# A change to a kernel

A Trainium2 kernel in raw Bass. Each change is traced through the code before it is run; then its result is given, and at the end why.

## The inputs

From the reference program:

~~~python
D_MODEL = 2048
BATCH = 1
SEQ = 256
DEPTH = 2
MIX_WIDTH = D_MODEL
RWKV_WIDTH = MIX_WIDTH // 2
RWKV_HEAD = 64
RWKV_HEADS = RWKV_WIDTH // RWKV_HEAD
DECAY_LORA = 64
ICLR_LORA = 64
VRES_LORA = 32
GATE_LORA = 128
ATTN_WIDTH = MIX_WIDTH - RWKV_WIDTH
ATTN_HEAD = 128
ATTN_HEADS = ATTN_WIDTH // ATTN_HEAD
MOBA_BLOCK = 256
MOBA_TOPK = 3
QUERY_CHUNK = 16
ROPE_THETA = 10000.0
D_FF = 4 * D_MODEL
NORM_EPS = 1e-6
LNX_EPS = 64e-5
N_SHIFT = 3 * RWKV_WIDTH + DECAY_LORA + ICLR_LORA + GATE_LORA
N_IN = N_SHIFT + 3 * ATTN_WIDTH
kernel_name = 'hybrid_rwkv7_moba_sandwich'
_drawn_inputs = setup_inputs
def setup_inputs(seed: int = 0) -> dict:
    key = jax.random.key(seed)
    ks = iter(jax.random.split(key, 32))
    nrm = lambda shape, scale: jax.random.normal(next(ks), shape, jnp.float32) * scale
    gain = lambda shape: 1.0 + nrm(shape, 0.05)
    unif = lambda shape: jax.random.uniform(next(ks), shape, jnp.float32)
    L, Lv, C = DEPTH, DEPTH - 1, RWKV_WIDTH
    return {
        'x': nrm((BATCH, SEQ, D_MODEL), 1.0),
        'norm_mix_pre': gain((L, D_MODEL)),
        'norm_mix_post': gain((L, D_MODEL)),
        'norm_mlp_pre': gain((L, D_MODEL)),
        'norm_mlp_post': gain((L, D_MODEL)),
        'w_in': nrm((L, D_MODEL, N_IN), D_MODEL ** -0.5),
        'w_in_vres': nrm((Lv, D_MODEL, VRES_LORA), D_MODEL ** -0.5),
        'shift_mu': unif((L, N_SHIFT)),
        'shift_mu_vres': unif((Lv, VRES_LORA)),
        'decay_w0': nrm((L, C), 0.5),
        'decay_w2': nrm((L, DECAY_LORA, C), 0.5 * DECAY_LORA ** -0.5),
        'iclr_a0': nrm((L, C), 0.5),
        'iclr_a2': nrm((L, ICLR_LORA, C), 0.5 * ICLR_LORA ** -0.5),
        'vres_v0': nrm((Lv, C), 0.5),
        'vres_v2': nrm((Lv, VRES_LORA, C), 0.5 * VRES_LORA ** -0.5),
        'gate_g2': nrm((L, GATE_LORA, C), GATE_LORA ** -0.5),
        'k_k': 0.85 + nrm((L, C), 0.05),
        'k_a': gain((L, C)),
        'r_k': nrm((L, RWKV_HEADS, RWKV_HEAD), 0.1),
        'lnx_gain': gain((L, C)),
        'lnx_bias': nrm((L, C), 0.01),
        'w_out': nrm((L, MIX_WIDTH, D_MODEL), MIX_WIDTH ** -0.5),
        'w_up': nrm((L, D_MODEL, D_FF), D_MODEL ** -0.5),
        'w_down': nrm((L, D_FF, D_MODEL), D_FF ** -0.5),
    }
def setup_inputs(seed=0):
    import zlib
    import numpy as np
    out = dict(_drawn_inputs(seed))
    spreads = {}
    factors = {'k_k': 4.206, 'lnx_bias': 5.364}
    for name, (base, spread) in spreads.items():
        noise = np.random.default_rng([zlib.crc32(name.encode()), seed]).standard_normal(out[name].shape)
        drawn = base * np.exp(spread * noise) if base else spread * noise
        out[name] = __import__('jax').numpy.asarray(drawn.astype(out[name].dtype))
    for name, factor in factors.items():
        out[name] = (out[name] * factor).astype(out[name].dtype)
    return out
~~~

## The kernel

This version passes the check below. Parts that the changes do not touch are left out, as marked.

~~~python
from contextlib import ExitStack
import numpy as np
import concourse.bass as bass
from concourse import mybir
F32 = mybir.dt.float32
F32R = mybir.dt.float32r
I8 = mybir.dt.uint8
ALU = mybir.AluOpType
ACT = mybir.ActivationFunctionType
AX = mybir.AxisListType
P = 128
SEQ = 256
D = 2048
DEPTH = 2
KT = D // P
C = 1024
HEAD = 64
PAIRS = C // P
# ... lines 19 to 21 left out
CHUNK = 64
NCH = SEQ // CHUNK
VRES = 32
DECAY_C = 0.5 * float(np.exp(-0.5))
SHIFT = DECAY_C * CHUNK
EPS = 1e-6
LNX_EPS = 64e-5
SCALE = P ** -0.5
LEVELS = 6
# ... lines 31 to 42 stand in the diff
    c[:, C_ID:C_ID + P] = row == col
    c[:, C_BLK:C_BLK + P] = row // HEAD == col // HEAD
    c[:, C_ONE:C_ONE + P] = 1
    same = row // CHUNK == col // CHUNK
    strict, incl = same & (row < col), same & (row <= col)
    c[:, C_GRAM:C_GRAM + 512] = np.concatenate([strict, incl, strict, incl], 1)
    tri = np.where(row <= col, 0, -1e30).T
    c[:, C_CAUS:C_CAUS + 384] = np.concatenate([tri, np.zeros((P, P)), tri], 1)
    half = P // 2
# ... lines 52 to 59 left out
    levels = np.zeros((P, LEVELS, 2, P // 2), np.float32)
# ... lines 61 to 66 left out
def trunk(nc, consts, levels, x, norm_mix_pre, norm_mix_post, norm_mlp_pre, norm_mlp_post, w_in, w_in_vres,
          shift_mu, shift_mu_vres, decay_w0, decay_w2, iclr_a0, iclr_a2, vres_v0, vres_v2,
          gate_g2, k_k, k_a, r_k, lnx_gain, lnx_bias, w_out, w_up, w_down, out):
    with ExitStack() as ctx:
        def sb(name, shape, dt=F32):
            return ctx.enter_context(nc.sbuf_tensor("b_" + name, shape, dt))
        def sem(name):
            return ctx.enter_context(nc.semaphore(name))
        bank = [ctx.enter_context(nc.psum_tensor(f"gemm_bank{i}", [P, 512], F32)) for i in range(4)]
        mb = [ctx.enter_context(nc.psum_tensor(f"mix_bank{i}", [P, 512], F32)) for i in range(4)]
# ... lines 77 to 79 left out
        xT = sb("xT", [P, KT, SEQ])
        hT = sb("hT", [P, KT, 2, SEQ], F32R)
        mT = sb("mT", [P, KT, 2, SEQ], F32R)
        yo = sb("yo", [P, KT, SEQ])
        xl = sb("xl", [P, 2, SEQ])
        vf = sb("vf", [P, PAIRS, SEQ])
        prm = sb("prm", [P, 3, P])
        drv = sb("drv", [P, DEPTH, NDRV])
        cst = sb("cst", [P, NCONST])
        lvl = sb("lvl", [P, LEVELS, 2, P // 2], I8)
        lact = sb("lact", [P, 3, SEQ])
        lw = sb("lw", [P, 3, P])
        zt = sb("zt", [P, 6, SEQ + 1])
        sh = sb("sh", [P, 3, SEQ])
# ... lines 94 to 102 left out
        AR = sb("AR", [P, 2, 2, P])
        ktl = sb("ktl", [P, 2, P])
        btl = sb("btl", [P, 2, P])
        tm = sb("tm", [P, 2, 3, P])
# ... lines 107 to 113 left out
        gs = sb("gs", [P, SEQ])
        small = sb("small", [P, 16])
        spare = sb("spare", [P, 1])
        qr = sb("qr", [P, 2, SEQ])
        xs = sb("xs", [P, 2, SEQ])
# ... lines 119 to 126 left out
        ident = cst[:, C_ID:C_ID + P]
        blk = cst[:, C_BLK:C_BLK + P]
        ones = cst[:, C_ONE:C_ONE + P]
# ... lines 130 to 132 left out
        hp = cst[:, C_SCAN:C_SCAN + NCH * (CHUNK + 1)]
        landed = [sem(f"slot{i}_landed") for i in range(ROUND)]
        hi_done = sem("hi_done")
        lo_done = sem("lo_done")
        slot_used = sem("slot_used")
        half_out = sem("half_out")
        tile_out = sem("tile_out")
# ... lines 140 to 152 stand in the diff
        l_diff, l_shift, l_tanh, l_ready = sem("l_diff"), sem("l_shift"), sem("l_tanh"), sem("l_ready")
        names = ["lw_in", "pair_done", "diffed", "shifted", "v_kept", "kk_sq", "lora_w", "lora_a", "lora_g", "lora_v",
                 "w_tanh", "a_tanh", "g_out", "v_tanh", "ld_ready", "cum_ready", "e_pos", "e_neg", "e_chunk",
                 "kf_ready", "k2_ready", "af_ready", "v_gate", "v_diff", "v_gated", "v_ready",
                 "t1_ready", "n2_sum", "n2_root", "n2_max", "n2_inv", "kk_ready", "b_ready", "scaled",
                 "bonus_sum", "bonus_ready", "turned", "tm_ready", "gram_sum", "gram_ready", "tt_reset",
                 "n_turned", "level_done", "x_sum", "x_out", "t_sum", "akv_sum", "akv_out", "r_sum", "r_out",
# ... lines 160 to 163 left out
        e = {n: sem("m_" + n) for n in names}
        start = {}
        k = t = 0
        for l in range(DEPTH):
            for name, slots, tiles in (("lora", 4, 2), ("vres", l and 1, l and 1), ("pairs", 96, 48),
                                       ("out", 32, 16), ("mlp", 256, 128)):
                start[l, name] = (k, t)
# ... lines 171 to 177 stand in the diff
            eng.wait_ge(const_in, 48)
            eng.wait_ge(semaphore, value)
        def blocks(ap, lv, odd):
# ... lines 181 to 186 left out
        def loop(eng, n, body):
            if n == 1:
                body(0)
            else:
                with eng.Fori(0, n) as i:
                    body(i)
        block = ctx.enter_context(nc.Block())
        @block.sync
        def _(sp):
            def fetch(k, d, parts):
                r = k % ROUND
                if not (isinstance(d, int) and k + 4 * d < ROUND):
                    sp.wait_ge(hi_done, k + 4 * d - ROUND + 1)
                    sp.wait_ge(lo_done, k + 4 * d - ROUND + 1)
                for a, b, src in parts:
                    sp.dma_start(raw[r][:, :, a:b], src).then_inc(landed[r], 32 // len(parts))
            def view(w):
                return w.rearrange("(kt p) n -> p kt n", p=P)
            def pair_group(l, k, d, i, g):
                w = view(w_in[l])
                a, b = ((0, C), (2 * C, N_SHIFT), (N_SHIFT + C, N_SHIFT + 2 * C))[g]
                for j in range(4):
# ... lines 209 to 225 stand in the diff
                    sp.wait_ge(lo_done, k - ROUND + 1)
                    r = k % ROUND
                    sp.dma_start(raw[r][:, :, :].rearrange("p a b -> p (a b)")[:, 0:KT * VRES]
# ... lines 229 to 241 left out
                for j, (g, s) in enumerate(OUT_ORDER):
                    r = (k + j) % ROUND
                    sp.wait_ge(hi_done, k + j - ROUND + 1)
                    sp.wait_ge(lo_done, k + j - ROUND + 1)
# ... lines 246 to 256 left out
                for q0, nq, last in runs(l):
                    def quarter(q):
                        qq = q + q0
# ... lines 260 to 271 left out
                    loop(sp, nq, quarter)
            sp.wait_ge(out_copied, 8)
            for u in range(2):
                sp.dma_start(out[0, P * u:P * u + P, :],
                             yo[:, 8 * u:8 * u + 8, :].rearrange("p a b -> p (a b)")).then_inc(stored, 16)
            sp.wait_ge(stored, 32)
# ... lines 278 to 284 stand in the diff
            pool.wait_ge(stage_clear, 1)
            for l in range(DEPTH):
                rows = [(MU, shift_mu[l], 26), (W0, decay_w0[l], 8), (A0, iclr_a0[l], 8), (KK, k_k[l], 8),
                        (KA, k_a[l], 8), (RK, r_k[l].rearrange("h d -> (h d)"), 8), (LG, lnx_gain[l], 8),
# ... lines 289 to 291 left out
                for at, src, n in rows:
                    pool.dma_start(stage[at:at + n, l, :], src.rearrange("(a b) -> a b", b=P)).then_inc(prm_in, 16)
# ... lines 294 to 303 stand in the diff
                pool.dma_start(lw[64:128, 0, :], iclr_a2[l][:, cols]).then_inc(e["lw_in"], 16)
                pool.dma_start(lw[:, 1, :], gate_g2[l][:, cols]).then_inc(e["lw_in"], 16)
# ... lines 306 to 308 left out
            pool.wait_ge(const_in, 48)
            def unit(l, i, n, tiles, after):
                pool.wait_ge(tile_out, tiles - 2)
                pool.wait_ge(e["x_free"], n + 1)
# ... lines 313 to 315 left out
                pool.wait_ge(e["pair_done"], n + 1)
                pool.wait_ge(tile_out, tiles)
# ... lines 318 to 320 left out
                if l:
                    pool.wait_ge(e["lora_v"], n + 1 - PAIRS)
                after()
                for a in range(4):
                    for b in range(2):
                        nc.gpsimd.tensor_copy(TT[:, a, b, :], ident).then_inc(e["tt_reset"], 1)
# ... lines 327 to 340 stand in the diff
            def tick(k, d, j, act, kt, b0, first, last):
                r = k % ROUND
# ... lines 343 to 355 left out
            def group(k, d, tiles, act, b0, made=None):
                if not (isinstance(tiles, int) and tiles <= 0):
                    pe.wait_ge(tile_out, tiles)
# ... lines 359 to 362 left out
            def pair_ticks(a, b, k, d, tiles):
                for x in range(a, b):
                    g, kt = x // KT, x % KT
                    if kt == 0:
                        pe.wait_ge(tile_out, tiles + 2 * (g == 2))
                    tick(k + x // SK, d, x % SK, hT, kt, (2, 0, 2)[g], kt == 0, kt == KT - 1)
            def last_ticks(a, b, k, tiles):
                for x in range(a, b):
                    if x < KT:
                        pair_ticks(x, x + 1, k, 0, tiles)
                        continue
                    g, s = OUT_ORDER[(x - KT) // SK]
# ... lines 375 to 402 stand in the diff
            def mixer(l, i, n, tiles, fill, more=True):
                V = n + 1
                pe.wait_ge(e["pair_done"], V)
# ... lines 406 to 410 left out
                mm(mb[0][:, 0:SEQ], lw[0:64, 0, :], lact[0:64, 0, :], start=True, stop=True).then_inc(e["lora_w"], 1)
                mm(mb[1][:, 0:SEQ], lw[64:P, 0, :], lact[64:P, 0, :], start=True, stop=True).then_inc(e["lora_a"], 1)
                mm(mb[2][:, 0:SEQ], lw[:, 1, :], lact[:, 1, :], start=True, stop=True).then_inc(e["lora_g"], 1)
# ... lines 414 to 418 left out
                if l:
                    pe.wait_ge(e["v_tanh"], V - PAIRS)
                mm(mb[3][:, SEQ:2 * SEQ], blk, t1[:, :], start=True, stop=True).then_inc(e["bonus_sum"], 1)
# ... lines 422 to 424 left out
                if l:
                    pe.wait_ge(e["v_ready"], V - PAIRS)
# ... lines 427 to 451 left out
                for unit in range(4):
                    h, u = unit // 2, unit % 2
                    at = P * u + HEAD * h
# ... lines 455 to 457 left out
                for lv in range(1, LEVELS):
                    for w in range(2):
# ... lines 460 to 462 left out
                        for unit in (2 * w, 2 * w + 1):
                            at = HEAD * (unit % 2)
# ... lines 465 to 468 left out
                    for w in range(2):
                        pe.wait_ge(e["x_out"], 2 * (LEVELS - 1) * n + 2 * lv - 1 + w)
                        for unit in (2 * w, 2 * w + 1):
                            at = HEAD * (unit % 2)
# ... lines 473 to 480 left out
                for c in range(NCH):
# ... lines 482 to 505 left out
                    if c % 2:
                        for h in range(2):
                            hs = slice(HEAD * h, HEAD * h + HEAD)
                            at = P * u + HEAD * h
# ... lines 510 to 535 left out
                mm(mb[1][:, P:2 * P], vt[:, 1, :], pt[:, 2 * P:3 * P], start=False, stop=True).then_inc(e["o_sum"], 1)
# ... lines 537 to 539 left out
                pe.wait_ge(e["y_norm"], V)
                for u in range(2):
                    m = turned(mb[0][:, P * u:P * u + P], yn[:, u, :], ident)
                m.then_inc(e["y_turned"], 1)
# ... lines 544 to 553 stand in the diff
                    pe.wait_ge(tile_out, t)
                    pe.wait_ge(hi_done, k + 1)
                    pe.wait_ge(lo_done, k + 1)
                    for kt in range(KT):
                        cols = slice(VRES * kt, VRES * kt + P)
# ... lines 559 to 568 left out
                def filler(ticks, end):
                    at = [0]
# ... lines 571 to 574 left out
                if l:
                    pe.wait_ge(e["pair_done"], PAIRS + 1)
# ... lines 577 to 580 left out
                mixer(l, PAIRS - 1, PAIRS * l + PAIRS - 1, t + 46, filler(
                    lambda a, b: last_ticks(a, b, k + 92, t + 46), 40), False)
                pe.wait_ge(e["pair_done"], PAIRS * (l + 1) + 1)
                last_ticks(40, 48, k + 92, t + 46)
                k, t = start[l, "out"]
                def turn(i):
# ... lines 587 to 597 stand in the diff
                        qq = q + q0
                        def up_turn(i):
                            for g in range(2):
                                group(k + 4 * g, qq * 16 + i * 2, t + 2 * g - 2 + qq * 32 + i * 4, hT, 2 * g,
                                      None if g else KT * (2 * l + 1))
                        loop(pe, 4, up_turn)
                        wait_alone(pe, tile_out, t + 16 + qq * 32)
                        def down_turn(i):
                            for g in range(2):
                                group(k + 32 + 4 * g, qq * 16 + i * 2, t + 16 + 2 * g - 2 + qq * 32 + i * 4, mT,
# ... lines 608 to 617 stand in the diff
                    u, tile = b8 // 4, 4 * (b8 % 4) + j
                    m = turned(bk[:, P * j:P * j + P], xT[:, tile, P * u:P * u + P], ident)
                m.then_inc(out_turned, 1)
        @block.scalar
        def _(act):
            f = nc.scalar.activation
            def hi(k, d=0):
                if isinstance(d, int) and k + 4 * d >= N_SLOTS:
                    return
                r = k % ROUND
                act.wait_ge(landed[r], 32 * (k // ROUND + 1) + 32 * d)
                if not (isinstance(d, int) and k + 4 * d < ROUND):
                    act.wait_ge(slot_used, k + 4 * d - ROUND + 1)
                f(whi[r][:, :], raw[r][:, :, :].rearrange("p a b -> p (a b)"), ACT.Copy).then_inc(hi_done, 1)
            def halves(k, d, tiles, b0, n=2):
                act.wait_ge(slot_used, k + 4 * d + 1)
                if not (isinstance(tiles, int) and tiles <= 0):
                    act.wait_ge(tile_out, tiles)
                for b in range(n):
                    f(xl[:, b, :], bank[b0 + b][:, SEQ:2 * SEQ], ACT.Copy).then_inc(half_out, 1)
            def group(k, d, tiles, b0):
# ... lines 639 to 666 stand in the diff
            def mixer(l, i, n, tiles, step, finish, more=True):
                V = n + 1
                half = lambda c: drv[:, l, bass.ds(c + i, 1)]
                finish(-1)
                act.wait_ge(e["lora_w"], V)
                f(eN[:, :, :].rearrange("p a b -> p (a b)"), mb[0][:, 0:SEQ], ACT.Tanh, bias=half(HALF),
                  scale=0.5).then_inc(e["w_tanh"], 1)
                act.wait_ge(e["lora_a"], V)
                f(ta[:, :], mb[1][:, 0:SEQ], ACT.Tanh, bias=half(HALF + 8), scale=0.5).then_inc(e["a_tanh"], 1)
                if l:
                    act.wait_ge(e["lora_v"], V - PAIRS)
                    f(kf[:, :], mb[3][:, 0:SEQ], ACT.Tanh, bias=half(HALF + 16), scale=0.5).then_inc(e["v_tanh"], 1)
# ... lines 679 to 681 left out
                f(eC[:, :], cs[:, :, CHUNK], ACT.Exp).then_inc(e["e_chunk"], 1)
                step(0)
                act.wait_ge(e["lora_g"], V)
                f(gs[:, :], mb[2][:, 0:SEQ], ACT.Copy).then_inc(e["g_out"], 1)
                step(1)
                for u in range(2):
                    act.wait_ge(e["turned"], 2 * n + u + 1)
# ... lines 689 to 730 left out
                f(ysq[:, :, :], yn[:, :, :], ACT.Square).then_inc(e["y_sq"], 1)
                act.wait_ge(e["y_var"], V)
                f(small[:, 4:8], small[:, 4:8], ACT.Sqrt, bias=col_lnx, scale=1.0 / HEAD).then_inc(e["y_root"], 1)
# ... lines 734 to 737 left out
                act.wait_ge(e["o_sum"], V)
                f(mT[:, bass.ds(PAIRS + i, 1), 0, :], mb[1][:, 0:256].unsqueeze(1), ACT.Copy).then_inc(e["o_hi"], 1)
                step(10)
# ... lines 741 to 754 stand in the diff
                group(k, 0, t, 2 * (1 - l))
                if l:
                    k, t = start[l, "vres"]
                    hi(k + LEAD)
# ... lines 759 to 776 left out
                mixer(l, PAIRS - 1, PAIRS * l + PAIRS - 1, t + 46,
                      lambda j: hi(k + 92 + j + LEAD) if j < 10 else None, finish, False)
                k, t = start[l, "out"]
# ... lines 780 to 791 stand in the diff
                    def quarter(q):
                        qq = q + q0
                        def up_turn(i):
                            for g in range(2):
                                T = t + 2 * g + qq * 32 + i * 4
                                group(k + 4 * g, qq * 16 + i * 2, T, 2 * g)
                                for b in range(2):
                                    act.wait_ge(up_relu, 64 * l + 2 * g + b + 1 + qq * 16 + i * 4)
                                    f(mT[:, bass.ds(i * 4 + 2 * g + b, 1), 0, :],
                                      AR[:, b, :, :].rearrange("p a b -> p (a b)").unsqueeze(1),
                                      ACT.Copy).then_inc(up_hi, 1)
                        loop(act, 4, up_turn)
# ... lines 804 to 816 stand in the diff
            flat = lambda ap: ap.rearrange("p a b -> p (a b)")
            def lo(k, d=0):
                if isinstance(d, int) and k + 4 * d >= N_SLOTS:
# ... lines 820 to 822 left out
                tt(wlo[r][:, :], flat(raw[r][:, :, :]), whi[r][:, :].bitcast(F32), ALU.subtract).then_inc(lo_done, 1)
            def sums(tiles, b0, dest, n=2):
                for b in range(n):
                    dve.wait_ge(half_out, tiles + b + 1)
                    tt(dest(b), bank[b0 + b][:, 0:SEQ], xl[:, b, :], ALU.add).then_inc(tile_out, 1)
# ... lines 828 to 830 left out
            def x_norm(m, l, gain):
# ... lines 832 to 834 left out
                def rest(j):
                    dve.wait_ge(h_hi, KT * m + j + 1)
                    tt(hT[:, j, 1, :], yo[:, j, :], hT[:, j, 0, :].bitcast(F32), ALU.subtract).then_inc(h_ready, 1)
                for j in range(KT):
                    stt(yo[:, j, :], xT[:, j, :], gain(j), t1[:, :], ALU.mult, ALU.mult).then_inc(h_f, 1)
# ... lines 840 to 843 left out
            def y_norm(m, gain):
                dve.wait_ge(root_y, m + 1)
# ... lines 846 to 861 stand in the diff
                    dve.wait_ge(e["diffed"], 3 * n + m + 1)
                    stt(sh[:, j, :], dsh[:, j, :], col(MU + PAIRS * j), zt[:, j, 1:], ALU.mult,
                        ALU.add).then_inc(e["shifted"], 1)
                dve.wait_ge(e["shifted"], 3 * n + 1)
                stt(rn[:, :], sh[:, 1, :], drv[:, l, bass.ds(KK2 + i, 1)], sh[:, 1, :], ALU.mult,
                    ALU.mult).then_inc(e["kk_sq"], 1)
            def mixer(l, i, n, tiles, step, finish, more=True):
# ... lines 869 to 872 left out
                ts(rn[:, :], rn[:, :], 1e-12, None, ALU.max).then_inc(e["n2_max"], 1)
# ... lines 874 to 877 left out
                ts(ldc[:, :, 1:], eN[:, :, :], -DECAY_C, -DECAY_C, ALU.mult, ALU.add).then_inc(e["ld_ready"], 1)
                dve.wait_ge(e["ld_ready"], V)
                nc.vector.tensor_tensor_scan(flat(cs[:, :, :]), hp, flat(ldc[:, :, :]), 0.0, ALU.mult,
                                             ALU.add).then_inc(e["cum_ready"], 1)
                dve.wait_ge(tile_out, tiles)
                dve.wait_ge(e["diffed"], 3 * n + 3)
                stt(sh[:, 2, :], dsh[:, 2, :], col(MU + PAIRS * 2), zt[:, 2, 1:], ALU.mult,
                    ALU.add).then_inc(e["shifted"], 1)
# ... lines 886 to 909 left out
                half = lambda j: AR[:, :, j, :].rearrange("p u (c t) -> p u c t", t=CHUNK)
# ... lines 911 to 1020 left out
                tt(y4, ys, wide(small[:, 0:4]), ALU.subtract).then_inc(e["y_cen"], 1)
                dve.wait_ge(e["y_sq"], V)
                nc.vector.tensor_reduce(small[:, 4:8], flat(ysq[:, :, :]).rearrange("p (a b) -> p a b", b=HEAD),
                                        AX.X, ALU.add).then_inc(e["y_var"], 1)
                dve.wait_ge(e["y_root"], V)
                nc.vector.reciprocal(small[:, 4:8], small[:, 4:8]).then_inc(e["y_rinv"], 1)
                dve.wait_ge(e["y_rinv"], V)
                tt(y4, y4, wide(small[:, 4:8]), ALU.mult).then_inc(e["y_norm"], 1)
# ... lines 1029 to 1036 left out
                tt(yf[:, :], mb[0][:, 0:SEQ], gs[:, :], ALU.mult).then_inc(e["y_scaled"], 1)
                dve.wait_ge(e["y_scaled"], V)
                tt(yf[:, :], yf[:, :], t1[:, :], ALU.add).then_inc(e["y_gated"], 1)
                step(11)
                if l == 0:
                    dve.wait_ge(e["v_kept"], V)
# ... lines 1043 to 1071 stand in the diff
                splits(k, 0)
                sums(t, 2 * (1 - l), lambda b: zt[:, 3 + b, 1:])
                if l:
# ... lines 1075 to 1080 stand in the diff
                    rows = slice(0, P if j < 2 else VRES)
                    tt(lact[rows, j, :], zt[rows, 3 + j, 0:SEQ], zt[rows, 3 + j, 1:], ALU.subtract).then_inc(l_diff, 1)
                    dve.wait_ge(l_diff, 2 * l + j + 1)
                    mu = prm[rows, l, MU + 24 + j:MU + 25 + j]
                    stt(lact[rows, j, :], lact[rows, j, :], mu, zt[rows, 3 + j, 1:], ALU.mult,
                        ALU.add).then_inc(l_shift, 1)
                dve.wait_ge(l_tanh, 2 * l + 2)
                ts(lact[:, 1, :], lact[:, 1, :], 0.5, 0.5, ALU.mult, ALU.add).then_inc(l_ready, 1)
                k, t = start[l, "pairs"]
                def place(g):
# ... lines 1091 to 1118 left out
                for q0, nq, last in runs(l):
                    def quarter(q):
                        qq = q + q0
                        def up_turn(i):
                            for g in range(2):
# ... lines 1124 to 1133 left out
                                for b in range(2):
                                    dve.wait_ge(up_hi, M + b + 1)
                                    at = bass.ds(i * 4 + 2 * g + b, 1)
# ... lines 1137 to 1139 left out
                        def down_turn(i):
                            for g in range(2):
# ... lines 1142 to 1148 left out
                                for b in range(2):
                                    dve.wait_ge(down_sum, M + b + 1)
                                    at = bass.ds(i * 4 + 2 * g + b, 1)
# ... lines 1152 to 1159 left out
            for b8 in range(8):
                dve.wait_ge(out_turned, b8 + 1)
                u, tile = b8 // 4, 4 * (b8 % 4)
                at = (16 * u + tile) * P
# ... lines 1164 to 1167 left out
def kernel(**inputs):
# ... lines 1169 to 1171 left out
    consts, levels = shape_constants()
# ... lines 1173 to 1181 left out
~~~

## The check

Each version is built for the chip and then run in the instruction-level simulator with its race detector on. The run must end, and the outputs must be finite and agree with the reference within bounds. A version can fail by a data race, a semaphore race, a deadlock, NaN or inf, wrong values, a read of memory that it has not written, or a refusal by the build. The simulator fills memory that was never written with NaN and refuses most reads of bytes that still belong to an earlier tile.

## Change 1, to the kernel above

~~~diff
--- before.py
+++ after.py
@@ -31,12 +31,14 @@
 ROUND = 4
 SK = 4
 LEAD = 3
+POOL_TILES = tuple(j for j in range(KT) if j % 3)
 OUT_TILES = ((0, 1, 2, 3), (8, 9, 10, 11), (4, 5, 12, 13), (6, 7, 14, 15))
 OUT_ORDER = ((0, 0), (0, 1), (0, 2), (1, 0), (1, 1), (1, 2), (0, 3), (1, 3))
 MU, MU_V, W0, A0, V0, KK, KA, RK, LG, LB, NPRM = 0, 26, 27, 35, 43, 51, 59, 67, 75, 83, 91
 HALF, HKA, OMKA, NKK, KK2, NDRV = 0, 24, 32, 40, 48, 56
-C_ID, C_BLK, C_ONE, C_GRAM, C_CAUS, C_COS, C_SIN, C_SCAN, C_COL = 0, 128, 256, 384, 896, 1280, 1536, 1792, 2052
-NCONST = C_COL + 4
+C_ID, C_BLK, C_ONE, C_COL, C_GRAM, C_CAUS, C_COS, C_SIN, C_SCAN = 0, 128, 256, 384, 388, 900, 1284, 1540, 1796
+NCONST = C_SCAN + NCH * (CHUNK + 1)
+NFIRST = C_GRAM
 def shape_constants():
     c = np.zeros((P, NCONST), np.float32)
     row, col = np.arange(P)[:, None], np.arange(P)[None, :]
@@ -140,13 +142,16 @@
         up_sum = sem("up_sum")
         up_relu = sem("up_relu")
         up_hi = sem("up_hi")
-        const_in, x_in, prm_in = sem("const_in"), sem("x_in"), sem("prm_in")
+        first_in, const_in, gain_in, prm_in = sem("first_in"), sem("const_in"), sem("gain_in"), sem("prm_in")
+        x_in = [sem("x_in_lower"), sem("x_in_upper")]
         stage_clear, lvl_ready = sem("stage_clear"), sem("lvl_ready")
         clears = sem("clears")
+        gain_turned, gain_ready = sem("gain_turned"), sem("gain_ready")
         prm_turned, prm_ready, drv_ready = sem("prm_turned"), sem("prm_ready"), sem("drv_ready")
         x_turned, x_ready = sem("x_turned"), sem("x_ready")
         sq_y, sum_y, root_y, inv_y = sem("sq_y"), sem("sum_y"), sem("root_y"), sem("inv_y")
-        used_y, scaled_y, step_y, down_sum = sem("used_y"), sem("scaled_y"), sem("step_y"), sem("down_sum")
+        acc_clear, used_y, scaled_y, down_sum = sem("acc_clear"), sem("used_y"), sem("scaled_y"), sem("down_sum")
+        step_y = [sem("step_y_vector"), sem("step_y_pool")]
         sq_x, sum_x, root_x, inv_x, used_x = sem("sq_x"), sem("sum_x"), sem("root_x"), sem("inv_x"), sem("used_x")
         h_f, h_hi, h_ready = sem("h_f"), sem("h_hi"), sem("h_ready")
         out_turned, out_copied, stored = sem("out_turned"), sem("out_copied"), sem("stored")
@@ -171,7 +176,10 @@
                 k, t = k + slots, t + tiles
         N_SLOTS = k
         def runs(l):
-            return [(0, 4, False)] if l < DEPTH - 1 else [(0, 3, False), (3, 1, True)]
+            return [(0, 3, False), (3, 1, True)]
+        def taken(m, j, who):
+            mine = [len(POOL_TILES), KT - len(POOL_TILES)][1 - who]
+            return mine * m + sum((a in POOL_TILES) == bool(who) for a in range(j + 1))
         def wait_alone(eng, semaphore, value):
             if not isinstance(value, int):
                 value = eng.snap(eng.to_reg(value))
@@ -209,17 +217,27 @@
                     kts = slice(SK * j, SK * j + SK)
                     fetch(k + j, d, [(0, P, w[:, kts, bass.ds(a + i * P, P)]),
                                      (P, 2 * P, w[:, kts, bass.ds(b + i * P, P)])])
-            sp.dma_start(yo[:, 0:8, :].rearrange("p a b -> p (a b)"), x[0, 0:P, :]).then_inc(x_in, 16)
-            sp.dma_start(yo[:, 8:16, :].rearrange("p a b -> p (a b)"), x[0, P:2 * P, :]).then_inc(x_in, 16)
-            sp.dma_start(cst[:, :], consts).then_inc(const_in, 16)
-            for place, a, b in ((qr, 0, 4), (xs, 4, LEVELS)):
-                sp.dma_start(place[:, :, :].rearrange("p a b -> p (a b)")[:, 0:P * (b - a)],
-                             levels[:, P * a:P * b]).then_inc(const_in, 16)
+            sp.dma_start(cst[:, 0:NFIRST], consts[:, 0:NFIRST]).then_inc(first_in, 16)
+            yx = yo[:, :, :].rearrange("p a b -> p (a b)").rearrange("p (u f) -> p u f", u=2)
+            for a in range(2):
+                half = slice(a * D // 2, (a + 1) * D // 2)
+                sp.dma_start(yx[:, :, half],
+                             x[0].rearrange("(u p) f -> p u f", p=P)[:, :, half]).then_inc(x_in[a], 16)
+            for j, g in enumerate((norm_mix_pre, norm_mix_post, norm_mlp_pre, norm_mlp_post)):
+                sp.dma_start(tm[32 * j:32 * j + 32, 0, 2, :],
+                             g.rearrange("l (a b) -> (l a) b", b=P)).then_inc(gain_in, 16)
+            def late_constants():
+                sp.dma_start(cst[:, NFIRST:], consts[:, NFIRST:]).then_inc(const_in, 16)
+                for place, a, b in ((qr, 0, 4), (xs, 4, LEVELS)):
+                    sp.dma_start(place[:, :, :].rearrange("p a b -> p (a b)")[:, 0:P * (b - a)],
+                                 levels[:, P * a:P * b]).then_inc(const_in, 16)
             for l in range(DEPTH):
                 w = view(w_in[l])
                 k, t = start[l, "lora"]
                 for j in range(4):
                     fetch(k + j, 0, [(0, 256, w[:, SK * j:SK * j + SK, 3 * C:3 * C + 256])])
+                if l == 0:
+                    late_constants()
                 if l:
                     k, t = start[l, "vres"]
                     sp.wait_ge(hi_done, k - ROUND + 1)
@@ -278,7 +296,7 @@
         @block.gpsimd
         def _(pool):
             stage = tm[:, :, :, :].rearrange("p a b c -> p (a b) c")
-            nc.gpsimd.memset(stage[:, 0:3, :], 0.0).then_inc(stage_clear, 1)
+            nc.gpsimd.memset(stage[:, 0:2, :], 0.0).then_inc(stage_clear, 1)
             nc.gpsimd.memset(zt[:, :, 0:1], 0.0).then_inc(clears, 1)
             nc.gpsimd.memset(ldc[:, :, 0:1], 0.0).then_inc(e["x_free"], 1)
             nc.gpsimd.memset(St[:, 0, :], 0.0).then_inc(e["pair_done"], 1)
@@ -294,10 +312,6 @@
                 if l:
                     pool.dma_start(stage[MU_V:MU_V + 1, l, 0:VRES],
                                    shift_mu_vres[l - 1:l, :]).then_inc(prm_in, 16)
-                for j, g in enumerate((norm_mix_pre, norm_mix_post, norm_mlp_pre, norm_mlp_post)):
-                    at = 64 * l + 16 * j
-                    pool.dma_start(stage[at:at + 16, 2, :],
-                                   g[l].rearrange("(a b) -> a b", b=P)).then_inc(prm_in, 16)
             def pair_weights(l, i):
                 cols = bass.ds(i * P, P)
                 pool.dma_start(lw[0:64, 0, :], decay_w2[l][:, cols]).then_inc(e["lw_in"], 16)
@@ -327,14 +341,35 @@
                 if l == 0:
                     pool.wait_ge(e["shifted"], 3 * n + 3)
                     nc.gpsimd.tensor_copy(vf[:, bass.ds(i, 1), :], sh[:, 2:3, :]).then_inc(e["v_kept"], 1)
+            def square_sum(m, a, i):
+                for j in range(4):
+                    J = KT * m + a + j + i * 4
+                    pool.wait_ge(sq_y, J + 1)
+                    if a + j or not isinstance(i, int):
+                        pool.wait_ge(used_y, J)
+                    nc.gpsimd.tensor_tensor(gs[:, :], gs[:, :], zt[:, j, 1:], ALU.add).then_inc(used_y, 1)
+            def take_in(m):
+                for j in POOL_TILES:
+                    pool.wait_ge(scaled_y, KT * m + j + 1)
+                    nc.gpsimd.tensor_tensor(xT[:, j, :], xT[:, j, :], yo[:, j, :], ALU.add).then_inc(step_y[1], 1)
             for l in range(DEPTH):
                 k, t = start[l, "pairs"]
                 loop(pool, PAIRS - 1, lambda i: unit(l, i, PAIRS * l + i, t + 4 + i * 6,
                                                      lambda: pair_weights(l, i + 1)))
                 unit(l, PAIRS - 1, PAIRS * l + PAIRS - 1, t + 6 * PAIRS - 2,
                      lambda: pair_weights(l + 1, 0) if l < DEPTH - 1 else None)
+                pool.wait_ge(e["pair_done"], PAIRS * (l + 1) + 1)
+                nc.gpsimd.memset(gs[:, :], 0.0).then_inc(acc_clear, 1)
+                pool.wait_ge(acc_clear, 2 * l + 1)
+                square_sum(2 * l, 0, 0)
+                loop(pool, 3, lambda i: square_sum(2 * l, 4, i))
+                take_in(2 * l)
                 pool.wait_ge(h_ready, KT * (2 * l + 2))
                 nc.gpsimd.memset(yof, 0.0).then_inc(clears, 1)
+                nc.gpsimd.memset(gs[:, :], 0.0).then_inc(acc_clear, 1)
+                pool.wait_ge(acc_clear, 2 * l + 2)
+                loop(pool, 4, lambda i: square_sum(2 * l + 1, 0, i))
+                take_in(2 * l + 1)
         @block.tensor
         def _(pe):
             mm, turned = nc.tensor.matmul, nc.tensor.transpose
@@ -375,28 +410,27 @@
                     if x in (16, 28):
                         pe.wait_ge(tile_out, tiles + 2 * g)
                     tick(k + x // SK, 0, x % SK, mT, OUT_TILES[s][x % SK], 2 * g, x in (16, 28), x in (43, 47))
-            def pre_norm(m, squares):
+            def x_sum(m):
                 for j in range(KT):
-                    pe.wait_ge(squares, KT * m + j + 1)
-                    mm(mb[0][:, 0:SEQ], ones, sh[:, j % 3, :], start=j == 0,
-                       stop=j == KT - 1).then_inc(used_x if squares is sq_x else used_y, 1)
-            pe.wait_ge(prm_in, 16 * (8 + 8 + 2 + 8))
-            pe.wait_ge(const_in, 48)
-            stage = tm[:, :, :, :].rearrange("p a b c -> p (a b) c")
-            for j in range(3):
-                m = turned(mb[3][:, P * j:P * j + P], stage[:, j, :], ident)
-            m.then_inc(prm_turned, 1)
-            pe.wait_ge(x_in, 32)
+                    pe.wait_ge(sq_x, KT * m + j + 1)
+                    mm(mb[0][:, 0:SEQ], ones, sh[:, j % 3, :], start=j == 0, stop=j == KT - 1).then_inc(used_x, 1)
+            def y_sum(m):
+                pe.wait_ge(used_y, KT * (m + 1))
+                mm(mb[0][:, 0:SEQ], ones, gs[:, :], start=True, stop=True).then_inc(sum_y, 1)
+            pe.wait_ge(first_in, 16)
             yx = yof.rearrange("p (u f) -> p u f", u=2)
             for b8 in range(8):
                 bk = (bank + mb)[b8]
-                if b8 == 7:
-                    pe.wait_ge(prm_ready, 1)
+                pe.wait_ge(x_in[b8 // 4], 16)
                 for q in range(2):
                     for u in range(2):
                         j = 2 * b8 + q
                         m = turned(bk[:, 256 * q + P * u:256 * q + P * u + P], yx[:, u, P * j:P * j + P], ident)
                 m.then_inc(x_turned, 1)
+            stage = tm[:, :, :, :].rearrange("p a b c -> p (a b) c")
+            pe.wait_ge(gain_in, 64)
+            pe.wait_ge(x_ready, 8)
+            turned(mb[1][:, 0:P], stage[:, 2, :], ident).then_inc(gain_turned, 1)
             def key_norms(n):
                 pe.wait_ge(e["kk_sq"], n + 1)
                 mm(mb[0][:, SEQ:2 * SEQ], blk, rn[:, :], start=True, stop=True).then_inc(e["n2_sum"], 1)
@@ -544,10 +578,14 @@
                 fill(100)
             for l in range(DEPTH):
                 if l == 0:
-                    pe.wait_ge(x_ready, 8)
-                    pre_norm(0, sq_x)
+                    x_sum(0)
                 k, t = start[l, "lora"]
                 group(k, 0, t, hT, 2 * (1 - l), KT * 2 * l)
+                if l == 0:
+                    pe.wait_ge(prm_in, 16 * (8 + 8 + 2))
+                    for j in range(2):
+                        m = turned(mb[2][:, P * j:P * j + P], stage[:, j, :], ident)
+                    m.then_inc(prm_turned, 1)
                 if l:
                     k, t = start[l, "vres"]
                     r = k % ROUND
@@ -587,11 +625,9 @@
                     for g in range(2):
                         group(k + 8 + 4 * g, i * 2, t + 2 + 2 * g + i * 4, mT, 2 * g)
                 loop(pe, 3, turn)
-                def norms(m):
-                    pre_norm(m, sq_y)
-                    pe.wait_ge(root_y, m + 1)
-                norms(2 * l)
-                pre_norm(2 * l + 1, sq_x)
+                y_sum(2 * l)
+                pe.wait_ge(root_y, 2 * l + 1)
+                x_sum(2 * l + 1)
                 k, t = start[l, "mlp"]
                 for q0, nq, last in runs(l):
                     def quarter(q):
@@ -608,10 +644,12 @@
                                       2 * g)
                         loop(pe, 4, down_turn)
                     loop(pe, nq, quarter)
-                norms(2 * l + 1)
+                y_sum(2 * l + 1)
                 if l < DEPTH - 1:
-                    pre_norm(2 * l + 2, sq_x)
-            pe.wait_ge(step_y, KT * 2 * DEPTH)
+                    pe.wait_ge(root_y, 2 * l + 2)
+                    x_sum(2 * l + 2)
+            for who in range(2):
+                pe.wait_ge(step_y[who], taken(2 * DEPTH - 1, KT - 1, who))
             for b8 in range(8):
                 bk = (bank + mb)[b8]
                 for j in range(4):
@@ -639,28 +677,34 @@
                 for j in range(4):
                     hi(k + LEAD + j, d)
                 halves(k + 3, d, tiles, b0)
-            def squares(m, src, sem_in, n_in, sem_out, used):
+            def x_squares(m, waits, between={}):
                 for j in range(KT):
-                    act.wait_ge(sem_in, n_in + j + 1)
+                    for semaphore, value in waits(j):
+                        act.wait_ge(semaphore, value)
                     if KT * m + j >= 3:
-                        act.wait_ge(used, KT * m + j - 2)
-                    f(sh[:, j % 3, :], src[:, j, :], ACT.Square).then_inc(sem_out, 1)
+                        act.wait_ge(used_x, KT * m + j - 2)
+                    f(sh[:, j % 3, :], xT[:, j, :], ACT.Square).then_inc(sq_x, 1)
+                    if j in between:
+                        hi(between[j])
+            def y_squares(m, a, i, t):
+                act.wait_ge(tile_out, t)
+                for b in range(2):
+                    J = KT * m + a + b + i * 4
+                    if not isinstance(J, int) or J >= 4:
+                        act.wait_ge(used_y, J - 3)
+                    f(zt[:, (a + b) % 4, 1:], yo[:, bass.ds(i * 4 + a + b, 1), :].rearrange("p a b -> p (a b)"),
+                      ACT.Square).then_inc(sq_y, 1)
             def x_norm(m):
                 act.wait_ge(used_x, KT * (m + 1))
                 f(t1[:, :], mb[0][:, 0:SEQ], ACT.Sqrt, bias=col_eps, scale=1.0 / D).then_inc(root_x, 1)
                 for j in range(KT):
                     act.wait_ge(h_f, KT * m + j + 1)
                     f(hT[:, j, 0, :], yo[:, j, :], ACT.Copy).then_inc(h_hi, 1)
-            def y_norm(m, tiles):
-                act.wait_ge(tile_out, tiles)
-                for j in range(KT):
-                    if KT * m + j >= 3:
-                        act.wait_ge(used_y, KT * m + j - 2)
-                    if j < 3:
-                        act.wait_ge(used_x, KT * (m + 1))
-                    f(sh[:, j % 3, :], yo[:, j, :], ACT.Square).then_inc(sq_y, 1)
-                act.wait_ge(used_y, KT * (m + 1))
+            def y_root(m):
+                act.wait_ge(sum_y, m + 1)
                 f(rn[:, :], mb[0][:, 0:SEQ], ACT.Sqrt, bias=col_eps, scale=1.0 / D).then_inc(root_y, 1)
+                if m < 2 * DEPTH - 1:
+                    x_squares(m + 1, lambda j: [(step_y[int(j in POOL_TILES)], taken(m, j, int(j in POOL_TILES)))])
             def key_norms(n):
                 act.wait_ge(e["n2_sum"], n + 1)
                 f(rn[:, :], mb[0][:, SEQ:2 * SEQ], ACT.Sqrt).then_inc(e["n2_root"], 1)
@@ -741,14 +785,8 @@
                 step(11)
                 act.wait_ge(e["y_gated"], V)
                 f(mT[:, bass.ds(i, 1), 0, :], yf[:, :].unsqueeze(1), ACT.Copy).then_inc(e["y_hi"], 1)
-            act.wait_ge(const_in, 48)
-            for j in range(LEAD):
-                hi(j)
-            for j in range(KT):
-                act.wait_ge(x_ready, j // 2 + 1)
-                if j >= 3:
-                    act.wait_ge(used_x, j - 2)
-                f(sh[:, j % 3, :], xT[:, j, :], ACT.Square).then_inc(sq_x, 1)
+            act.wait_ge(first_in, 16)
+            x_squares(0, lambda j: [(x_ready, j // 2 + 1)], {7: 0, 11: 1, 15: 2})
             for l in range(DEPTH):
                 x_norm(2 * l)
                 k, t = start[l, "lora"]
@@ -780,12 +818,14 @@
                 for g in range(2):
                     hi(k + 6 + g + LEAD)
                     halves(k + 6 + g, 0, t + 2 * g, 2 * g)
+                    act.wait_ge(e["pair_done"], PAIRS * (l + 1) + 1)
+                    y_squares(2 * l, 2 * g, 0, t + 2 * g + 2)
                 def turn(i):
                     for g in range(2):
                         group(k + 8 + 4 * g, i * 2, t + 4 + 2 * g + i * 4, 2 * g)
+                        y_squares(2 * l, 4 + 2 * g, i, t + 6 + 2 * g + i * 4)
                 loop(act, 3, turn)
-                y_norm(2 * l, t + KT)
-                squares(2 * l + 1, xT, step_y, KT * 2 * l, sq_x, used_x)
+                y_root(2 * l)
                 x_norm(2 * l + 1)
                 k, t = start[l, "mlp"]
                 for q0, nq, last in runs(l):
@@ -804,13 +844,13 @@
                         def down_turn(i):
                             for g in range(2):
                                 group(k + 32 + 4 * g, qq * 16 + i * 2, t + 16 + 2 * g + qq * 32 + i * 4, 2 * g)
+                                if last:
+                                    y_squares(2 * l + 1, 2 * g, i, t + 18 + 2 * g + qq * 32 + i * 4)
                         loop(act, 3 if last else 4, down_turn)
                         if last:
                             down_turn(3)
                     loop(act, nq, quarter)
-                y_norm(2 * l + 1, t + 8 * KT)
-                if l < DEPTH - 1:
-                    squares(2 * l + 2, xT, step_y, KT * (2 * l + 1), sq_x, used_x)
+                y_root(2 * l + 1)
         @block.vector
         def _(dve):
             tt, ts, stt = nc.vector.tensor_tensor, nc.vector.tensor_scalar, nc.vector.scalar_tensor_tensor
@@ -846,16 +886,18 @@
                 nc.vector.reciprocal(rn[:, :], rn[:, :]).then_inc(inv_y, 1)
                 dve.wait_ge(inv_y, m + 1)
                 def add(j):
-                    dve.wait_ge(scaled_y, KT * m + j + 1)
-                    tt(xT[:, j, :], xT[:, j, :], yo[:, j, :], ALU.add).then_inc(step_y, 1)
+                    if j not in POOL_TILES:
+                        dve.wait_ge(scaled_y, KT * m + j + 1)
+                        tt(xT[:, j, :], xT[:, j, :], yo[:, j, :], ALU.add).then_inc(step_y[0], 1)
                 for j in range(KT):
                     stt(yo[:, j, :], yo[:, j, :], gain(j), rn[:, :], ALU.mult, ALU.mult).then_inc(scaled_y, 1)
                     if j:
                         add(j - 1)
                 add(KT - 1)
-                dve.wait_ge(step_y, KT * (m + 1))
+                for who in range(2):
+                    dve.wait_ge(step_y[who], taken(m, KT - 1, who))
             def gain(l, which):
-                return lambda j: prm[:, 2, 64 * l + 16 * which + j:64 * l + 16 * which + j + 1]
+                return lambda j: prm[:, 2, 32 * which + 16 * l + j:32 * which + 16 * l + j + 1]
             def key_norms(l, i, n):
                 col = lambda c: prm[:, l, bass.ds(c + i, 1)]
                 for m, j in enumerate((1, 0)):
@@ -1043,29 +1085,34 @@
                 dve.wait_ge(e["y_hi"], V)
                 tt(mT[:, bass.ds(i, 1), 1, :], yf[:, :].unsqueeze(1), mT[:, bass.ds(i, 1), 0, :].bitcast(F32),
                    ALU.subtract).then_inc(e["pair_done"], 1)
-            dve.wait_ge(const_in, 48)
-            for place, a, b in ((qr, 0, 4), (xs, 4, LEVELS)):
-                nc.vector.tensor_copy(lvl[:, a:b, :, :].rearrange("p a b c -> p (a b c)"),
-                                      flat(place[:, :, :])[:, 0:P * (b - a)]).then_inc(lvl_ready, 1)
-            dve.wait_ge(lvl_ready, 2)
-            dve.wait_ge(prm_turned, 1)
-            nc.vector.tensor_copy(flat(prm[:, :, :]), mb[3][:, 0:384]).then_inc(prm_ready, 1)
-            dve.wait_ge(prm_ready, 1)
-            for l in range(DEPTH):
-                pl = lambda c, n=8: prm[:, l, c:c + n]
-                ts(drv[:, l, HALF:HALF + 24], pl(W0, 24), 0.5, None, ALU.mult)
-                ts(drv[:, l, HKA:HKA + 8], pl(KA), 0.5, None, ALU.mult)
-                ts(drv[:, l, OMKA:OMKA + 8], pl(KA), -0.5, 1.0, ALU.mult, ALU.add)
-                ts(drv[:, l, NKK:NKK + 8], pl(KK), -1.0, None, ALU.mult)
-                tt(drv[:, l, KK2:KK2 + 8], pl(KK), pl(KK), ALU.mult).then_inc(drv_ready, 1)
             for b8 in range(8):
                 dve.wait_ge(x_turned, b8 + 1)
                 nc.vector.tensor_copy(flat(xT[:, 2 * b8:2 * b8 + 2, :]), (bank + mb)[b8][:, :]).then_inc(x_ready, 1)
+            dve.wait_ge(gain_turned, 1)
+            nc.vector.tensor_copy(prm[:, 2, :], mb[1][:, 0:P]).then_inc(gain_ready, 1)
             dve.wait_ge(x_ready, 8)
-            dve.wait_ge(clears, 1)
-            dve.wait_ge(e["x_free"], 1)
+            dve.wait_ge(gain_ready, 1)
             for j in range(LEAD):
                 lo(j)
+            def parameters():
+                dve.wait_ge(const_in, 48)
+                for place, a, b in ((qr, 0, 4), (xs, 4, LEVELS)):
+                    nc.vector.tensor_copy(lvl[:, a:b, :, :].rearrange("p a b c -> p (a b c)"),
+                                          flat(place[:, :, :])[:, 0:P * (b - a)]).then_inc(lvl_ready, 1)
+                dve.wait_ge(lvl_ready, 2)
+                dve.wait_ge(prm_turned, 1)
+                nc.vector.tensor_copy(flat(prm[:, 0:2, :]), mb[2][:, 0:256]).then_inc(prm_ready, 1)
+                dve.wait_ge(prm_ready, 1)
+                for l in range(DEPTH):
+                    pl = lambda c, n=8: prm[:, l, c:c + n]
+                    ts(drv[:, l, HALF:HALF + 24], pl(W0, 24), 0.5, None, ALU.mult)
+                    ts(drv[:, l, HKA:HKA + 8], pl(KA), 0.5, None, ALU.mult)
+                    ts(drv[:, l, OMKA:OMKA + 8], pl(KA), -0.5, 1.0, ALU.mult, ALU.add)
+                    ts(drv[:, l, NKK:NKK + 8], pl(KK), -1.0, None, ALU.mult)
+                    tt(drv[:, l, KK2:KK2 + 8], pl(KK), pl(KK), ALU.mult).then_inc(drv_ready, 1)
+                dve.wait_ge(drv_ready, DEPTH)
+                dve.wait_ge(clears, 1)
+                dve.wait_ge(e["x_free"], 1)
             for l in range(DEPTH):
                 x_norm(2 * l, l, gain(l, 0))
                 k, t = start[l, "lora"]
@@ -1075,6 +1122,8 @@
                     k, t = start[l, "vres"]
                     lo(k + LEAD)
                     sums(t, 2, lambda b: zt[:, 5, 1:], 1)
+                if l == 0:
+                    parameters()
                 t_all = start[l, "pairs"][1]
                 dve.wait_ge(tile_out, t_all)
                 for j in range(2 + l):
~~~

### Trace

1. Hunks in order.
 - Constants: `POOL_TILES`, `C_COL` moved to 384, `NFIRST` = 388.
 - Semaphores: `first_in`, `gain_in`, two `x_in`, `gain_turned`, `gain_ready`, `acc_clear`, two `step_y`. `runs` ends in a `last` quarter on both layers; `taken` is new.
 - SP: constants in two parts, x by feature halves, gains into `tm[.., 0, 2, :]`, late levels.
 - Pool: memset of `stage[:, 0:2]`, `square_sum` into `gs`, `take_in` on `xT`.
 - PE: `x_sum`, `y_sum`, gain transpose into `mb[1]`, parameter transpose into `mb[2]`.
 - ACT: `x_squares`, `y_squares` into `zt`, `y_root`.
 - DVE: split residual add, new `gain` index, `parameters()` after the lora sums.

2. Constant layout. 384+4=388, +512=900, +384=1284, +256=1540, +256=1796, then 260 scan columns. `NFIRST` = 388 covers `ident`, `blk`, `ones` and the bias columns. Early readers are PE (`first_in` 16) and ACT (`first_in` 16). Pool keeps `pool.wait_ge(const_in, 48)` before its ident copies, and DVE waits for it in `parameters()`. Three late DMAs of 16 make 48.

3. Loading x. `half` for a=0 is features 0..1023 of both row halves. PE step b8 reads features 256·b8 to 256·b8+255; b8=3 ends at 1023, and `x_in[b8 // 4]` switches at b8=4. Each semaphore has one DMA and a wait for its full 16, as the Trainium skill's DMA page demands.

4. Gains. `stage` flattens (a b), so `stage[:, 2, :]` is `tm[:, 0, 2, :]`. Each DMA fills 32 partitions in (l a) order; four fill 128. Column 32·which + 16·l + j agrees with the new `gain`. Pool's memset now covers blocks 0 and 1 only, so it is disjoint from the gain DMAs. Four DMAs give 64. `prm_in` loses eight gain DMAs: the old 8+8+2+8 becomes 8+8+2.

5. Banks at start. Does the gain transpose overwrite x in `mb[1]` (b8=5)? PE first waits `x_ready` 8, so all eight copies are done. That wait also protects `mb[0]` for `x_sum(0)` and banks 2, 3 for lora. DVE reads `mb[1]` while PE writes `mb[0]`: different banks. The parameter transpose takes `mb[2]`; the next printed writer is `lora_g` in the mixer, whose operand `lact` is produced by DVE after `parameters()` has read the bank.

6. Does the opening lock up? ACT squares j=0..2, then needs `used_x`. PE needs `x_ready` 8 and `gain_in` 64, and neither needs ACT. `hi(0)`, `hi(1)`, `hi(2)` follow j=7, 11, 15. DVE's `lo(0..2)` waits for them, then enters `x_norm(0)`, while ACT goes on to `x_norm` after all its squares. Slots 0..3 are fetched without a slot wait, and `late_constants` follows them. `parameters()` waits for `prm_turned`, which PE issues after the lora ticks; the splits those ticks need precede `parameters()` on DVE. No cycle arises.

7. `zt` column 0: the lora `sums` write only `1:`, and the first printed read of column 0 is after `dve.wait_ge(clears, 1)`. `drv_ready` counts one per layer, and `DEPTH` = 2 is right.

8. `y_squares` for m=0. Before the loop, g=0 and 1 give J=0,1,2,3 in `zt` 0..3, waiting tile_out t+2 and t+4. In `turn`, a=4+2g: i=0 gives J=4..7, slots 0..3, with `used_y` ≥ 1..4. That is exactly J-3, the add that frees the same slot. The last trip, i=2, g=1, b=1, gives J=15, tile 15, tile_out t+16. Pool waits `sq_y` J+1 with the same slot j. For m=1, J=16 waits `used_y` 13, likewise right.

9. Are `zt` and `gs` still in mixer use? ACT waits `pair_done` = 8(l+1)+1 before its first square, and Pool waits the same before the `gs` memset. The final `pair_done` follows DVE's `y_scaled` read of `gs` and, through `v_kept` and the o and y chains, the earlier readers. Pool's own consecutive adds to `gs` wait `used_y` J. The first skips it but has `acc_clear` 2l+1.

10. Reuse of `gs` for m=2l+1: Pool waits `h_ready` KT(2l+2). That lies behind `root_y`, hence behind PE's `y_sum(2l)` read. `acc_clear` 2l+2 then precedes the adds. At l=1 the `gs` writes of the mixers come behind `root_y` of m=1 through DVE and PE.

11. `mb[0]` around the norms. `y_sum(0)` follows the last mixer. ACT reads at `sum_y`, and PE waits `root_y` before `x_sum` overwrites it. `y_sum(1)` comes after MLP matmuls gated by `h_ready`, so ACT's `root_x` read is finished. For the final norm PE has no `root_y` wait, but its `step_y` waits are behind DVE's scaling by `rn`, which follows `root_y`.

12. Residual split. `POOL_TILES` is 1,2,4,5,7,8,10,11,13,14: ten tiles, leaving six. `taken` picks index 1-who: who=1 gives 10, who=0 gives 6. For m=0, j=3, who=0: tiles 0 and 3, so 2. Final waits are 24 and 40. DVE waits on both sides before `x_norm` rewrites `yo`, and Pool clears `yof` only after `h_ready`. `x_squares` waits the count of the right engine per tile.

13. `sh` has lost its squares of y, so `x_squares` needs only `used_x` KT·m+j-2 within a norm. Mixer readers are behind the `pair_done` wait on ACT.

14. `last` on layer 0. With nq=1 `loop` calls `quarter(0)`, so qq=3 is an int. `down_turn(3)` passes int d, and `hi` returns early only when k+4d ≥ `N_SLOTS`, so layer 0 still prefetches layer 1. The wait t+18+2g+qq·32+i·4 ends at t+128, the old `t + 8 * KT`. The DVE lines that tie `tile_out` to the `yo` add are left out; the old norm read `yo` on the same semaphore at its final value.

15. Could ACT waiting for `tile_out` inside a group starve PE or DVE? `hi` for that group and its `halves` are issued first, DVE's `sums` needs just `half_out`, and Pool's adds, once `gs` is cleared, need `sq_y` and Pool's own earlier adds (`used_y`). This is free of a cycle.

16. The new operands are fp32 SBUF on Pool; Pool touches no PSUM. Semaphores grow by about eight.

17. Forecast: no fault is found. The riskiest access is ACT's write of `zt` during the output projection; `act.wait_ge(e["pair_done"], PAIRS * (l + 1) + 1)` and `act.wait_ge(used_y, J - 3)` close it. The remaining doubt is the unseen DVE down loop. The version is expected to pass.

Verdict before the run: it passes the check (chance of passing: 80 in 100).

### Result

The version passed the check.

## Why change 1 passed

A near version failed with a semaphore race:

~~~text
SemaphoreRace: PE (I-1959) waits for semaphore $114 x_in >= 16, which can be met by SP (I-53) (incremented it to 16) and also by SP (I-54) (incremented it to 32): on hardware the wait may pass after either.
~~~

From that version to this one:

~~~diff
--- before.py
+++ after.py
@@ -143,6 +143,6 @@
         up_relu = sem("up_relu")
         up_hi = sem("up_hi")
-        first_in, const_in, x_in, gain_in, prm_in = (sem(n) for n in ("first_in", "const_in", "x_in", "gain_in",
-                                                                      "prm_in"))
+        first_in, const_in, gain_in, prm_in = sem("first_in"), sem("const_in"), sem("gain_in"), sem("prm_in")
+        x_in = [sem("x_in_lower"), sem("x_in_upper")]
         stage_clear, lvl_ready = sem("stage_clear"), sem("lvl_ready")
         clears = sem("clears")
@@ -220,7 +220,8 @@
             sp.dma_start(cst[:, 0:NFIRST], consts[:, 0:NFIRST]).then_inc(first_in, 16)
             yx = yo[:, :, :].rearrange("p a b -> p (a b)").rearrange("p (u f) -> p u f", u=2)
-            for a in (0, D // 2):
-                sp.dma_start(yx[:, :, a:a + D // 2],
-                             x[0].rearrange("(u p) f -> p u f", p=P)[:, :, a:a + D // 2]).then_inc(x_in, 16)
+            for a in range(2):
+                half = slice(a * D // 2, (a + 1) * D // 2)
+                sp.dma_start(yx[:, :, half],
+                             x[0].rearrange("(u p) f -> p u f", p=P)[:, :, half]).then_inc(x_in[a], 16)
             for j, g in enumerate((norm_mix_pre, norm_mix_post, norm_mlp_pre, norm_mlp_post)):
                 sp.dma_start(tm[32 * j:32 * j + 32, 0, 2, :],
@@ -421,5 +422,5 @@
             for b8 in range(8):
                 bk = (bank + mb)[b8]
-                pe.wait_ge(x_in, 16 if b8 < 4 else 32)
+                pe.wait_ge(x_in[b8 // 4], 16)
                 for q in range(2):
                     for u in range(2):
~~~

The change splits x into two DMAs over feature halves, and PE's transposes start on the first half. That is its easiest place to break: for b8 = 0 to 3 PE may read `yx` once DMA a = 0 has landed, and for b8 = 4 to 7 once a = 1 has.

The passing version gives each DMA its own semaphore, `.then_inc(x_in[a], 16)`, and PE waits `pe.wait_ge(x_in[b8 // 4], 16)`. Feature 1023 is the last of b8 = 3, so the index turns at the half.

The near version counted both DMAs on one `x_in` and waited for 16, then 32. The message names it: PE (I-1959) waiting for `x_in >= 16` can be met by SP (I-53) or by SP (I-54). The three differing hunks make, increment and wait on the pair instead.

The rule behind the message stands in the Trainium skill's DMA page: the writes of two DMAs are not ordered by their queue, two in flight on one semaphore can fill each other's count, and each in-flight slot that is waited for separately needs its own. By that page the near version could read unlanded x on a chip; not run. `gain_in` may stay shared by four DMAs, because its only printed wait is for the full 64.

The trace in hindsight. The forecast was right. Step 3 decided it: "Each semaphore has one DMA and a wait for its full 16" is the line the near version lacks, though step 17 ranked the `zt` writes as riskier.

One count is off. Step 16 says "Semaphores grow by about eight"; `first_in`, `gain_in`, `gain_turned`, `gain_ready` and `acc_clear` are five, and splitting `x_in` and `step_y` adds one each, so seven.

Step 5 rests on PE's wait for `lact` before `lora_g`, which is not printed. Step 14 says that the DVE lines tying `tile_out` to the `yo` add are left out. The pass settles both for the simulator.

To carry over. When one load is split into several DMAs so that a consumer can start on the first part, check that each partial wait has a semaphore that only its own DMA increments, or that every increment it does not count is ordered after the wait or after the increments it counts; without that order a shared one suits only a wait for the full total.
